# A change to a kernel

A Trainium2 kernel in Tile. Each change is traced through the code before it is run; then its result is given, and at the end why.

## The inputs

From the reference program:

~~~python
D_MODEL = 1024
BATCH = 1
SEQ = 128
DEPTH = 1
DEC_BATCH = 1
DEC_SEQ = 512
PAST_LEN = 128
GRID_W = 64
EPS = 1e-6
CONV_W = 3
N_BRANCH = 4
D_A = 256
H_B = 4
DK_B = 64
DV_B = 64
DQK_B = H_B * DK_B
D_B = H_B * DV_B
HGRN_CHUNK = 32
H_C = 4
HD_C = 64
D_C = H_C * HD_C
NA_ROWS = 8
NA_COLS = 16
NA_QCB = NA_COLS
NA_KCB = 2 * NA_COLS
G_D = 4
D_D = 256
CHUNK_D = 128
D_FF = 2816
IN_SIZES = (D_A, D_A, D_A, DQK_B, DQK_B, DQK_B, D_B, D_B, D_C, D_C, D_C, D_D, D_D)
W_IN = sum(IN_SIZES)
IN_SPLITS = tuple(int(s) for s in np.cumsum(IN_SIZES)[:-1])
kernel_name = 'hybrid_gated_mixers_diffusion_step'
_drawn_inputs = setup_inputs
def setup_inputs(seed: int = 0) -> dict:
    key = jax.random.key(seed)
    ks = jax.random.split(key, 32)
    f32 = jnp.float32
    D = D_MODEL
    def nrm(i, shape, scale):
        return jax.random.normal(ks[i], shape, f32) * scale
    return {
        'x_prompt': nrm(0, (BATCH, SEQ, D), 1.0),
        'x_sample': nrm(1, (DEC_BATCH, DEC_SEQ, D), 1.0),
        'cache_k': nrm(2, (DEC_BATCH, DEPTH, H_C, PAST_LEN, HD_C), 1.0),
        'cache_v': nrm(3, (DEC_BATCH, DEPTH, H_C, PAST_LEN, HD_C), 1.0),
        'state_hgrn': nrm(4, (DEC_BATCH, DEPTH, 2, H_B, DK_B, DV_B), 0.5),
        'c': nrm(5, (DEC_BATCH, D), 1.0),
        'c_ctx': nrm(6, (D,), 1.0),
        'norm1_g': 1.0 + nrm(7, (DEPTH, D), 0.05),
        'norm2_g': 1.0 + nrm(8, (DEPTH, D), 0.05),
        'w_ada': nrm(9, (DEPTH, D, 6 * D), 0.5 * D ** -0.5),
        'b_ada': nrm(10, (DEPTH, 6 * D), 0.01),
        'w_in': nrm(11, (DEPTH, D, W_IN), D ** -0.5),
        'conv_a_w': nrm(12, (DEPTH, CONV_W, D_A), CONV_W ** -0.5),
        'conv_a_b': nrm(13, (DEPTH, D_A), 0.01),
        'hgrn_lb': nrm(14, (DEPTH, 2, DQK_B), 0.5),
        'hgrn_norm_g': 1.0 + nrm(15, (DEPTH, D_B), 0.05),
        'na_rpb': nrm(16, (DEPTH, H_C, 2 * NA_ROWS - 1, 2 * NA_COLS - 1), 0.1),
        'gmlp_norm_g': 1.0 + nrm(17, (DEPTH, D_D), 0.05),
        'gmlp_ws': nrm(18, (DEPTH, G_D, CHUNK_D, CHUNK_D), CHUNK_D ** -0.5),
        'gmlp_b': 1.0 + nrm(19, (DEPTH, G_D, CHUNK_D), 0.05),
        'w_br_a': nrm(20, (DEPTH, D_A, D), D_A ** -0.5),
        'w_br_b': nrm(21, (DEPTH, D_B, D), D_B ** -0.5),
        'w_br_c': nrm(22, (DEPTH, D_C, D), D_C ** -0.5),
        'w_br_d': nrm(23, (DEPTH, D_D, D), D_D ** -0.5),
        'w_gate': nrm(24, (DEPTH, D, N_BRANCH * D), D ** -0.5),
        'b_gate': nrm(25, (DEPTH, N_BRANCH * D), 0.01),
        'w_o': nrm(26, (DEPTH, D, D), D ** -0.5),
        'w_up': nrm(27, (DEPTH, D, 2 * D_FF), D ** -0.5),
        'ffn_conv_w': nrm(28, (DEPTH, CONV_W, 2 * D_FF), CONV_W ** -0.5),
        'ffn_conv_b': nrm(29, (DEPTH, 2 * D_FF), 0.01),
        'w_down': nrm(30, (DEPTH, D_FF, D), D_FF ** -0.5),
        'final_norm_g': 1.0 + nrm(31, (D,), 0.05),
    }
def setup_inputs(seed=0):
    import zlib
    import numpy as np
    out = dict(_drawn_inputs(seed))
    spreads = {}
    factors = {'cache_k': 5.01,
     'cache_v': 4.28,
     'state_hgrn': 8.0,
     'norm2_g': 3.999,
     'b_ada': 3.288,
     'conv_a_b': 47.643,
     'hgrn_norm_g': 8.0,
     'na_rpb': 64.0,
     'gmlp_norm_g': 6.602,
     'gmlp_b': 6.509,
     'b_gate': 8.0,
     'ffn_conv_b': 8.0}
    for name, (base, spread) in spreads.items():
        noise = np.random.default_rng([zlib.crc32(name.encode()), seed]).standard_normal(out[name].shape)
        drawn = base * np.exp(spread * noise) if base else spread * noise
        out[name] = __import__('jax').numpy.asarray(drawn.astype(out[name].dtype))
    for name, factor in factors.items():
        out[name] = (out[name] * factor).astype(out[name].dtype)
    return out
~~~

## The kernel

This version passes the check below. Parts that the changes do not touch are left out, as marked.

~~~python
from contextlib import ExitStack
import numpy as np
import concourse.bass as bass
import concourse.tile as tile
from concourse import mybir
from concourse._compat import with_exitstack
F32 = mybir.dt.float32
F32R = mybir.dt.float32r
U8 = mybir.dt.uint8
AF = mybir.ActivationFunctionType
ALU = mybir.AluOpType
AX = mybir.AxisListType
P = 128
HD = [4, 5, 2.1, 7, 2.2, 1.4, 1.5, 5, 2.0, 2, 11]
OUTS = 1
NPAIR = 22
BRIDGE = 4
LORD = "0 8 w00 w10 w20 1 9 2 10 3 11 w01 w11 w21 4 5 12 13"
BOOT = """
sq0 sq1 sc0a sc0b tu0a scv tu0b xo0a. sc1a sq2 bada tu1a warm24 xo0b xo1a sq3 sc1b lbs tu1b sc2a sq4
sc2b tu2a xo1b tu2b ad0 xo2a. sc3a sc3b xo2b. tu3a sc4a ad8 ev0 wh0a sc4b tu4a xo3a tr0 ev8. xo4a. tr8
rd0 tu4b rd8 md0 wh2a tu3b warm8 md8 xo4b hh0 ad1 wl2a xo3b. ev1 m20HH hm0 m00HH wh1a tr1 ad9 rd1 wl0a
m20LH ev9. m10HH wl1a ad2 tr9 ev2. md1 m00LH rd9 m10LH hl0 ad10 md9 tr2 m00HL ev10 hh1 m10HL rd2 tr10
md2 ad3 rd10 md10 m20HL hh2 hm1 m01LH m21LH m21HH hl1 m11LH ev3. m12HH wh0b m12LH hm2 m21HL wh1b m01HL
wl0b m11HL wh2b m02HH m22HH wl1b m22LH m11HH hl2 ad11 tr3 ev11. wl2b m02LH m02HL m22HL rd3 tr11 md3 adj2
rd11 md11 hh3 m12HL evj2 m01HH trj2 adj6 exp hm3 rdj2 hl3 m23HH m03HH m13LH evj6 m13HL m03HL mdj2 trj6
lb m03LH adj3 rdj6 sig mdj6 m23HL evj3 m13HH trj3 m23LH hh4 rdj3 adj7 mdj3 hh5 m24LH evj7 m04LH trj7
m24HH rdj7 hm4. hm5 m25LH m15HH m05LH mdj7 m05HH w3h m14LH hl5 m04HH m25HH hl4 m15LH hh6 m05HL m25HL w3l
m14HL m04HL hh7 m26HH m16HH hm6 m26LH m06HH hm7. m07LH hl6 m07HH m17HH m27HH hl7 m06HL m06LH m16HL m27HL
# ... lines 30 to 36 stand in the diff
TS = 512
HC = 320
D = 1024
EPS = 1e-6
DFF = 2816
NFF = DFF // P
OFF = dict(ax=0, ab=256, ac=512, q=768, ff=1024, fb=1280, i=1536, g=1792,
           cq=2048, ck=2304, cv=2560, du=2816, dv=3072)
SECTIONS = ["ff", "fb", "q", "i", "g", "dv", "du", "ck", "cq", "cv", "ac", "ax", "ab"]
C_C, C_BADA, C_N1, C_N2 = 0, 16, 64, 72
C_CAW, C_CAB, C_LB, C_HN, C_GN, C_BG = 80, 86, 88, 92, 94, 96
PREV = [(0, 320, 1), (320, 511, 321), (512, 639, 513)]
NEXT = [(1, 320, 0), (320, 512, 319), (513, 640, 512)]
@with_exitstack
def tile_step(ctx: ExitStack, tc: tile.TileContext, a: dict, outs: list, dbg=None):
    nc = tc.nc
    y_prompt, y_sample, o_ck, o_cv, o_st = outs
    PSUM = bass.MemoryType.PSUM
    const = ctx.enter_context(tc.tile_pool(name="const", bufs=1))
    big = ctx.enter_context(tc.tile_pool(name="big", bufs=1))
    wp = ctx.enter_context(tc.tile_pool(name="wp", bufs=3))
    rp = ctx.enter_context(tc.tile_pool(name="rp", bufs=3))
    gp = ctx.enter_context(tc.tile_pool(name="gp", bufs=4))
    dram = ctx.enter_context(tc.tile_pool(name="dram", bufs=1, space=bass.MemoryType.DRAM))
    sp = ctx.enter_context(tc.tile_pool(name="sp", bufs=2))
    psg = ctx.enter_context(tc.tile_pool(name="psg", bufs=2, space=PSUM))
    psm = ctx.enter_context(tc.tile_pool(name="psm", bufs=4, space=PSUM))
    now = [0.0]
    jobs = []
    busy = [False]
    def pe(us):
        now[0] += us
    def step(j):
        try:
            j[0] = now[0] + (next(j[1]) or 0.0) * j[2]
        except StopIteration:
            jobs.remove(j)
    def tick(us):
        now[0] += us
        if busy[0]:
            return
        busy[0] = True
        for j in list(jobs):
            if j[0] <= now[0]:
                step(j)
        busy[0] = False
    def start(gen, delay=0.0, slack=1.0):
        jobs.append([now[0] + delay, gen, slack])
    def drain(done):
        busy[0] = True
        while not done():
            assert jobs
            for j in list(jobs):
                step(j)
            now[0] += 1.0
        busy[0] = False
    cnt = [0]
    def nm(s):
        cnt[0] += 1
        return f"{s}_{cnt[0]}"
    def region(tag, shape, dt=F32):
        return big.tile(shape, dt, tag=tag, name=nm(tag))
    def pm():
        return psm.tile([P, 512], F32, tag="m", name=nm("m"))
    def pg():
        return psg.tile([P, 2, 512], F32, tag="g", name=nm("g"))
    fixed, boot = [False], [True]
    class Ordered:
        def __init__(self, eng, flag=fixed):
            self.eng, self.flag = eng, flag
        def __getattr__(self, name):
            f = getattr(self.eng, name)
            def call(*args, **kw):
                r = f(*args, **kw)
                return tc.keep_in_program_order(r) if self.flag[0] else r
            return call if self.flag[0] or self.flag is fixed else f
    ten, vec, pool = [Ordered(e, boot) for e in (nc.tensor, nc.vector, nc.gpsimd)]
    act, mm = Ordered(nc.scalar, boot).activation, ten.matmul
    ovec, opool, oact = Ordered(nc.vector), Ordered(nc.gpsimd), Ordered(nc.scalar).activation
    def dump(name, ap):
        if dbg is not None and name in dbg:
# ... lines 118 to 157 left out
                wraw[i] = rp.tile([P, 8, P], F32, tag="raw", name=nm("raw"))
# ... lines 159 to 179 left out
    def ada_cols(fs, tag, homes, gap, last):
# ... lines 181 to 191 left out
        for f in fs:
# ... lines 193 to 215 left out
            while "hgrn_out" in R and "hgrn_done" not in R:
# ... lines 217 to 244 left out
        raw = rp.tile([P, kt, P], F32, tag="raw", name=nm("raw"))
# ... lines 246 to 263 left out
        raw = rp.tile([P, nk, nc_], F32, tag="raw", name=nm("raw"))
# ... lines 265 to 296 left out
    R = {}
# ... lines 298 to 357 left out
    def hgrn():
# ... lines 359 to 361 left out
        at = region("MG0", [P, 2, 10, P])
# ... lines 363 to 497 left out
        while "g_done" not in R:
# ... lines 499 to 592 left out
    def attn():
        while "yd" not in R:
# ... lines 595 to 778 left out
    def tok_tile(sec, kh, w):
        if kh == 0:
            g0, g1 = pg(), pg()
            R[sec + "_ps"] = [g0[:, 0, :], g0[:, 1, :], g1[:, 0, :], g1[:, 1, :], pm()]
# ... lines 783 to 860 left out
    def g_operands():
        while "cg" not in R:
# ... lines 863 to 868 left out
        while "ya" not in R:
# ... lines 870 to 878 left out
        for i, x, t, key in ((7, a21, "F", "scores"), (5, a22, "X1", "yc"), (6, a11, "X0", "yc")):
            while key not in R:
# ... lines 881 to 899 left out
        r = [rp.tile([P, 10, P], F32, tag="raw", name=nm("raw"))]
        r.append(region("G", [P, 10, P]) if p_ % 2 else rp.tile([P, 10, P], F32, tag="raw", name=nm("raw")))
# ... lines 902 to 987 left out
            gb = gw[p_, "gt", 1] = gp.tile([P, T], F32, tag="gt", name=nm("gb"))
            gprod(b1, p_, 1, True)
            oact(b3 if q >= 0 else ga[:, 0:HC], b1, AF.Copy)
        if q >= 0:
            g_sig(q, 1, gw[q, "gt", 1], gw[q, "gt", 1])
            g_merge(q, 1, g_branch(q, 1))
            if PAIRS[q] in ((0, 3), (1, 3)):
                n_, t, y = ("yb", "E", ybd) if PAIRS[q][0] == 0 else ("yc", "A", ycd)
                R[n_] = region(t, [P, 2, 2, T], F32R)
                pool.dma_start(R[n_], y)
        if not inner:
            return
        if nx:
            g_a(n, r[n])
        gprod(b3, p_, 2, q < 0)
        if q < 0:
            g_split(3, gx["t3"][0])
            ovec.tensor_tensor(ga[:, 0:HC], b3, ga[:, 0:HC], ALU.add)
        g_sig(p_, 0, ga[:, 0:HC], b3 if q >= 0 else ga[:, 0:HC])
        gprod(b1, p_, 6, False)
        oact(gb[:, 0:HC], b1, AF.Copy)
        if nx:
            g_sums(n, r[n])
        b2 = pm()[:, 0:HC]
        gprod(b2, p_, 5, True)
        if nx:
            g_b(n)
        gprod(b1, p_, 7, False)
        oact(gb[:, HC:T], b1, AF.Copy)
        pb = g_branch(p_, 0)
        ovec.tensor_tensor(gb[:, HC:T], b2, gb[:, HC:T], ALU.subtract)
        if nx:
            g_c(n, r[n])
            if n + 1 < GPAIR:
                r[n + 1] = gp_load(n + 1)
        gprod(b1, p_, 4, False)
        g_sig(p_, 0, ga[:, HC:T], b1)
        gprod(b2, p_, 3, False)
        g_merge(p_, 0, pb)
        ovec.tensor_tensor(gb[:, 0:HC], b2, gb[:, 0:HC], ALU.subtract)
    def g_first(r):
        drain(lambda: "ada39" in R)
        g_a(0, r[0])
        g_sums(0, r[0])
        g_b(0)
        g_c(0, r[0])
        return r
    def g_all(r):
        drain(lambda: "gx3" in R)
        r[1] = gp_load(1)
        fixed[0] = True
        for p_ in range(GPAIR + 1):
            if p_ == GPAIR:
                fixed[0] = False
                for j in range(GATES + 1, GATES + 3):
                    ld[j] = units[j][0]()
                    rd[j] = units[j][1](ld[j])
            g_pair(p_, r)
        for n in range(0, 8, 2):
            mh.append(region(MHT[n // 2], [P, 2, 2, T], F32R))
            x = merged[n // 4][:, n % 4:n % 4 + 2, :]
            act(mh[-1][:, 0], x, AF.Copy)
            vec.tensor_tensor(mh[-1][:, 1], x, mh[-1][:, 0].bitcast(F32), ALU.subtract)
    if GPAIR:
        GATES = len(units)
        units.append((lambda: {0: gp_load(0)}, g_first, g_all))
    x2 = []
    hh = []
    st2 = const.tile([P, 16], F32, name="st2")
    wo = {}
    def wo_tile(nh, kk_, w):
        if (nh, kk_) == (0, 0):
            start(up_early(), 1)
            drain(lambda: "ada39" in R)
            grows["g1"] = gain_load(0, "F")
            xr0 = region("X0", [P, 2560])
            xr1 = region("X1", [P, 2560])
            xr2 = region("G", [P, 1280])
            x2.extend([xr0[:, 0:1024], xr0[:, 1024:2048], xr1[:, 0:1024], xr1[:, 1024:2048],
                       xr2[:, 0:1024]])
            for t in range(5):
                pool.dma_start(x2[t], xsrc[t])
            g0, g1, m0 = pg(), pg(), pm()
            wo["acc"] = [m0, g0[:, 0, :], g1[:, 0, :], g0[:, 1, :], g1[:, 1, :]]
        wo[kk_] = w
        if nh == 1 and kk_ < 3:
            return
        for t in range(5):
            m = pm() if nh == 1 else wo["acc"][t]
            for q in (range(4) if nh == 1 else (kk_,)):
                for k in (2 * q, 2 * q + 1):
                    for i, (hx, hw) in enumerate(((0, 0), (0, 1), (1, 0))):
                        mm(m, mh[k // 2][:, hx, k % 2, t * P:(t + 1) * P], wo[q][:, hw, k % 2, :],
                           start=(k == 0 and i == 0), stop=(k == 7 and i == 2))
                    tick(0.65)
            if kk_ < 3:
                continue
            v = 0 if t < 4 else 1
            tmp = gp.tile([P, 512], F32, tag="gt", name=nm("wt"))
            cs = slice(nh * 512, nh * 512 + 512)
            vec.tensor_tensor(tmp, m, grows["g1"][:, v, cs], ALU.mult)
            xs = x2[t][:, cs]
            vec.tensor_tensor(xs, xs, tmp, ALU.add)
            if nh == 1:
                start(norm2(t))
                tick(0)
    x2d = dram.tile([5, P, D], F32, name="x2d")
    def norm2(t):
        if not hh:
            hh.append(region("XH", [P, 4, 4, HC], F32R))
            hh.append(region("XL0", [P, 2, 4, HC], F32R))
            hh.append(region("C", [P, 2, D]))
            hh.append(region("XL1", [P, 2, 4, HC]))
        nc.sync.dma_start(x2d[t], x2[t])
        xn = hh[2][:, t % 2, :]
        act(xn, x2[t], AF.Square, accum_out=st2[:, t:t + 1])
        rstd(st2[:, 8 + t:9 + t], st2[:, t:t + 1], 1, 1.0 / D)
        vec.tensor_scalar(xn, x2[t], st2[:, 8 + t:9 + t], None, ALU.mult)
        if t == 2:
            hh.append(region("X0", [P, 2, 4, HC]))
        yield HD[3]
        v = 0 if t < 4 else 1
        t0, t1 = t * P, (t + 1) * P
        parts = [(c, max(t0, c * HC) - c * HC, min(t1, (c + 1) * HC) - c * HC, max(t0, c * HC) - t0,
                  min(t1, (c + 1) * HC) - t0) for c in range(2) if max(t0, c * HC) < min(t1, (c + 1) * HC)]
        for q in range(2):
            m = pm()
            for k in range(4):
                ten.transpose(m[:, k * P:(k + 1) * P], xn[:, (q * 4 + k) * P:(q * 4 + k + 1) * P],
                                    ident)
            pe(0.43)
            for (c, c0, c1, i0, i1) in parts:
                f = hh[3 + c][:, q]
                for k in range(4):
                    kk_ = q * 4 + k
                    sc, bi = modt[:, 32 + kk_, v:v + 1], modt[:, 24 + kk_, v:v + 1]
                    if q == 0 or t > 2:
                        act(f[:, k, c0:c1], m[:, k * P + i0:k * P + i1], AF.Identity, scale=sc, bias=bi)
                    else:
                        vec.tensor_scalar(f[:, k, c0:c1], m[:, k * P + i0:k * P + i1], sc, bi,
                                          ALU.mult, ALU.add)
                if c == 0:
                    w = hh[0][:, 2 * q:2 * q + 2]
                elif q == 1:
                    w = hh[1][:, 0:2]
                else:
                    continue
                act(w[:, 0, :, c0:c1], f[:, :, c0:c1], AF.Copy)
                vec.tensor_tensor(w[:, 1, :, c0:c1], f[:, :, c0:c1], w[:, 0, :, c0:c1].bitcast(F32),
                                  ALU.subtract)
        R["n2_%d" % t] = True
    for nh in range(2):
        for kk_ in range(4):
            plain(lambda nh=nh, kk_=kk_: rows(a["w_o"][nh, kk_], 2, 512,
                                              "MG0" if (nh, kk_) == (1, 0) else None),
                  lambda w, nh=nh, kk_=kk_: wo_tile(nh, kk_, w))
    actd = dram.tile([NPAIR, P, T + 1], F32, name="actd")
    fx = {}
    up = {}
    def up_load(p_):
        r = []
        for h in range(2):
            if h == 1 and p_ % 2 == 1:
                r.append(region("G", [P, 2, 4, P]))
            else:
                r.append(rp.tile([P, 2, 4, P], F32, tag="raw", name=nm("raw")))
            nc.sync.dma_start(r[h], a["w_up"][p_, h])
        return r
    def unit(p_, i):
        tag = None if p_ % 2 else ("MG1" if p_ == 0 else "MG0", "E", "C")[i]
        if tag is None:
            return wp.tile([P, 5, 4, P], F32R, tag="w", name=nm("w"))
        return region(tag, [P, 5, 4, P], F32R)
    def up_ah(p_, raw):
        w = up[p_, "A"] = unit(p_, 0)
        oact(w[:, 0:2], raw, AF.Copy)
    def low_dma(w, x):
        oact(w, x, AF.Copy, scale=-1.0)
        opool.dma_start(w, x, accum_op=ALU.add)
    def up_al(p_, raw):
        w = up[p_, "A"]
        ovec.tensor_tensor(w[:, 2:4], raw, w[:, 0:2].bitcast(F32), ALU.subtract)
    def sums(p_):
        if "S" not in fx:
            fx["S"] = region("F", [P, 5, 4, P])
        return fx["S"]
    upd = dram.tile([6, P, 5, 4, P], F32, name="upd")
    def up_early():
        x = region("XH", [P, 5, 8, P])
        ra, r1, r2 = x[:, 0], x[:, 3], x[:, 4]
        r3 = region("XL1", [P, 8, P])
        rb = region("H", [P, 8, P])
        for r, p_, h in ((r2, 2, 0), (r3, 3, 0), (ra, 0, 0), (rb, 0, 1), (r1, 1, 0)):
            nc.sync.dma_start(r, a["w_up"][p_, h].rearrange("p a b c -> p (a b) c"))
        flat = lambda v: v.rearrange("p a b c -> p (a b) c")
        def part(hi, lo, v):
            act(hi, v, AF.Copy)
            vec.tensor_tensor(lo, v, hi.bitcast(F32), ALU.subtract)
        yield UE[0]
        for r, tag, i in ((r2, "XL0", 0), (r3, "C", 1)):
            w = region(tag, [P, 4, 4, P], F32R)
            part(flat(w[:, 0:2]), flat(w[:, 2:4]), r)
            nc.sync.dma_start(upd[i][:, 0:4], w.bitcast(F32))
            yield UE[1]
        for p_, r, tag in ((0, ra, "MG1"), (1, r1, "S0")):
            w = up[p_, "A"] = region(tag, [P, 4, 4, P], F32R)
            part(flat(w[:, 0:2]), flat(w[:, 2:4]), r)
            yield UE[1]
        s = x[:, 1:3].rearrange("p a b c -> p (a b) c")
        q = [s[:, 4 * i:4 * i + 4] for i in range(4)]
        for p_, r, o in ((0, ra, rb), (1, r1, ra)):
            b11, b21, b22, b12 = r[:, 0:4], r[:, 4:8], o[:, 0:4], o[:, 4:8]
            vec.tensor_tensor(q[0], b11, b12, ALU.add)
            vec.tensor_tensor(q[1], q[0], b22, ALU.add)
            vec.tensor_tensor(q[2], b12, b22, ALU.add)
            yield UE[1]
            vec.tensor_tensor(q[3], q[1], b21, ALU.add)
            if p_ == 0:
                nc.sync.dma_start(ra, a["w_up"][1, 1].rearrange("p a b c -> p (a b) c"))
            b, c = [region(t, [P, 5, 4, P], F32R) for t in ("XL1", "XL0")]
            part(flat(b[:, 0:2]), flat(b[:, 2:4]), s[:, 0:8])
            part(b[:, 4], c[:, 4], q[2])
            nc.sync.dma_start(upd[2 + 2 * p_], b.bitcast(F32))
            yield UE[1]
            for i, v in enumerate((q[3], b22)):
                part(c[:, i], c[:, 2 + i], v)
            nc.sync.dma_start(upd[3 + 2 * p_], c.bitcast(F32))
            yield UE[2]
        R["early"] = True
    def up_back(p_, u, w, i, n):
        up[p_, u] = w
        pool.dma_start(w[:, 0:n], upd[i][:, 0:n])
    def up_sums(p_, r, part):
        s = sums(p_)
        (b11, b21), (b22, b12) = [[x[:, i] for i in range(2)] for x in r]
        if part == 0:
            ovec.tensor_tensor(s[:, 0], b11, b12, ALU.add)
            ovec.tensor_tensor(s[:, 1], s[:, 0], b22, ALU.add)
            ovec.tensor_tensor(s[:, 2], b12, b22, ALU.add)
        else:
            ovec.tensor_tensor(s[:, 3 + p_ % 2], s[:, 1], b21, ALU.add)
    def up_b(p_):
        s = sums(p_)
        b = up[p_, "B"] = unit(p_, 1)
        c = up[p_, "C"] = unit(p_, 2)
        oact(b[:, 0:2], s[:, 0:2], AF.Copy)
        oact(b[:, 4], s[:, 2], AF.Copy)
        return b, c
    def up_bl(p_):
        s, b, c = sums(p_), up[p_, "B"], up[p_, "C"]
        ovec.tensor_tensor(b[:, 2:4], s[:, 0:2], b[:, 0:2].bitcast(F32), ALU.subtract)
        ovec.tensor_tensor(c[:, 4], s[:, 2], b[:, 4].bitcast(F32), ALU.subtract)
    def up_c(p_, r):
        c = up[p_, "C"]
        for i, x in enumerate((sums(p_)[:, 3 + p_ % 2], r[1][:, 0])):
            oact(c[:, i], x, AF.Copy)
            low_dma(c[:, 2 + i].rearrange("p b c -> p (b c)"), x.rearrange("p b c -> p (b c)"))
    def prod(o, p_, i, first, part=None):
        u, ih, il = PROD[i]
        wh = up[p_, u][:, ih]
        wl = up[p_, "C" if i == 7 else u][:, il]
        xh_, xl_ = fx["x"][i]
        for k in range(4) if part is not None else ():
            for j, (w, x) in enumerate(((wl, xh_),) if part else ((wh, xh_), (wh, xl_))):
                mm(o, w[:, k, :], x[:, k, :], start=(first and not part and k == 0 and j == 0),
                   stop=(part == 1 and k == 3), skip_group_check=True)
                tick(0.147)
        for k in range(4) if part is None else ():
            for j, (w, x) in enumerate(((wh, xh_), (wh, xl_), (wl, xh_))):
                mm(o, w[:, k, :], x[:, k, :], start=(first and k == 0 and j == 0),
                   stop=(k == 3 and j == 2), skip_group_check=True)
            tick(0.44)
    def up_start(p_):
        if p_ == 2 or p_ == 3:
            up[p_, "b"] = [pm()[:, 0:HC], None]
        else:
            g = pg()
            up[p_, "b"] = [g[:, 0, 0:HC], g[:, 1, 0:HC]]
        if p_ >= BRIDGE:
            prod(up[p_, "b"][0], p_, 1, True)
            first_copy(p_)
        b3 = up[p_, "b3"] = pm()[:, 0:HC]
        if p_ >= BRIDGE:
            prod(b3, p_, 2, True)
        else:
            for part in range(2):
                prod(up[p_, "b"][0], p_, 1, True, part)
                prod(b3, p_, 2, True, part)
        if p_ < BRIDGE - 1:
            first_copy(p_)
            first_sum(p_)
    def first_copy(p_):
        s1 = up[p_, "s1"] = gp.tile([P, HC], F32, tag="gt", name=nm("s1"))
        oact(s1, up[p_, "b"][0], AF.Copy)
    def first_sum(p_):
        ovec.tensor_tensor(ubuf(p_, 0)[:, 1:1 + HC], up[p_, "b3"], up[p_, "s1"], ALU.add)
    UW = 642
    def ubuf(p_, i):
        key = ("MG1", "X0")[i] + "u"
        if key not in fx:
            fx[key] = region(key[:-1], [P, 2560])
            for j in range(4):
                z = fx[key][:, UW * j:UW * j + 1]
                opool.memset(z, 0.0)
                if j < 3:
                    opool.memset(fx[key][:, UW * j + TS + 1:UW * j + TS + 2], 0.0)
        o = UW * (p_ % 3)
# ... lines 1295 to 1426 left out
        for p_ in range(BRIDGE):
# ... lines 1428 to 1437 left out
        for p_ in range(NPAIR + 1):
# ... lines 1439 to 1452 left out
    def actk(nh, k):
        if k < 2:
            if nh == 0:
# ... lines 1456 to 1470 left out
    acc = {}
# ... lines 1472 to 1479 left out
    def down_prep(nh, kk_, pr):
# ... lines 1481 to 1488 left out
        for k in (2 * kk_, 2 * kk_ + 1):
            i = (nh * NFF + k) % 8
            s = fx["s"][i]
            hl = [s[:, 0, :], s[:, 1, :]]
            high = act(hl[0], actk(nh, k), AF.Copy)
            if nh == 0 and kk_ in (1, 2):
                tc.keep_in_program_order(high)
            vec.tensor_tensor(hl[1], actk(nh, k), hl[0].bitcast(F32), ALU.subtract)
            sl.append(hl)
        return w, sl
    def down_tile(nh, kk_, ws):
        if (nh, kk_) == (0, 3):
            x2[0:2] = [x2r("X0")[:, 0:1024], x2r("X0")[:, 1024:2048]]
            x2[4] = x2r("G")[:, 0:1024]
        if (nh, kk_) == (0, 10):
# ... lines 1504 to 1506 left out
        if kk_ == 0:
            if nh == 0:
                g0, g1, m0 = pg(), pg(), pm()
                acc[0] = [g0[:, 0, :], g0[:, 1, :], g1[:, 0, :], g1[:, 1, :], m0]
            else:
                ms = [pm(), pm(), pm()]
                g0, g1 = pg(), pg()
                acc[1] = ms + [g0[:, 0, :], g1[:, 0, :], pm()]
        batch = [ws]
        if nh == 1 and kk_ >= 8:
            acc.setdefault("hold", []).append(ws)
            if kk_ < 10:
                return
            batch = acc["hold"]
        last = kk_ == 10
        for t in range(5):
            halves = ((0, 256), (256, 512)) if nh == 1 and t == 4 else ((0, 512),)
            for c0, c1 in halves:
                for bi, (w, sl) in enumerate(batch):
                    for k in range(2):
                        for i, (hx, hw) in enumerate(((0, 0), (0, 1), (1, 0))):
                            mm(acc[nh][t + c0 // 256][:, 0:c1 - c0], sl[k][hx][:, t * P:(t + 1) * P], w[:, hw, k, c0:c1],
                               start=(kk_ == 0 and k == 0 and i == 0),
                               stop=(last and bi == len(batch) - 1 and k == 1 and i == 2))
                        tick(0.65 * (c1 - c0) / 512)
                if last:
                    down_out(nh, t, c0, c1)
    def down_out(nh, t, c0, c1):
        v = 0 if t < 4 else 1
        cs = slice(nh * 512 + c0, nh * 512 + c1)
        tmp = gp.tile([P, 512], F32, tag="gt", name=nm("dt"))[:, 0:c1 - c0]
        vec.tensor_tensor(tmp, acc[nh][t + c0 // 256][:, 0:c1 - c0], grows["g2"][:, v, cs], ALU.mult)
# ... lines 1539 to 1542 left out
        if nh == 0:
# ... lines 1544 to 1562 left out
    for nh in range(2):
        for kk_ in range(11):
            units.append((lambda nh=nh, kk_=kk_: rows(a["w_down"][nh, kk_], 2, 512, None, False),
                          lambda pr, nh=nh, kk_=kk_: down_prep(nh, kk_, pr),
                          lambda w, nh=nh, kk_=kk_: down_tile(nh, kk_, w)))
# ... lines 1568 to 1834 left out
~~~

## The check

Each version is built for the chip and then run in the instruction-level simulator with its race detector on. The run must end, and the outputs must be finite and agree with the reference within bounds. A version can fail by a data race, a semaphore race, a deadlock, NaN or inf, wrong values, a read of memory that it has not written, or a refusal by the build. The simulator fills memory that was never written with NaN and refuses most reads of bytes that still belong to an earlier tile. Tile gives a tile its slot at its first write; tiles of one tag take their slots in the order in which the code first writes them, while other ready work may be reordered; a deadlock over slots is found when the kernel is built. The race detector takes semaphore waits and drains, with what follows from them, as order. Queue order serves between TensorE's matmuls and transposes, except in the row-tile case below; on another engine it does not order a compute instruction's write after an earlier compute instruction's read, whatever the distance. It also counts as data races, when nothing orders them, two engines on one PSUM bank and 32-partition quadrant, reads included; two matmuls from different row tiles of one tiling mode into one bank and quadrant; and two Pool instructions in which different Q7 cores both read or both write the same 16 partitions, the cores being counted from each operand's start partition. A wait on an engine's compute instruction covers its earlier compute instructions. Most reads of SBUF or PSUM bytes last written under another tensor's name are refused, padding included.

## Change 1, to the kernel above

~~~diff
--- before.py
+++ after.py
@@ -30,7 +30,7 @@
 m17LH m07HL m15HL m17HL m16LH m14HH m24HL m26HL m27LH
 """.split()
 WARM = 100
-UE = [5, 3, 9]
+UE = [5, 3, 11]
 NPL = 2
 LOWD = ("ac", "ax", "ab", "d")
 T = 640
~~~

### Trace

1. The diff has one hunk. `UE = [5, 3, 9]` becomes `UE = [5, 3, 11]`. `UE[2]` is yielded only in `up_early`, after each `nc.sync.dma_start(upd[3 + 2 * p_], c.bitcast(F32))`. No operand, shape or bank changes; the emission order of that generator against other jobs may change. The tags it touches are XH, XL1, XL0, C, MG1, S0 and H.

2. The clock: `step` sets `j[0] = now[0] + yield * slack`, and `tick` runs jobs whose time has come, in list order. `wo_tile(0,0)` calls `start(up_early(), 1)`. Its `drain(lambda: "ada39" in R)` finds the key already set, because `g_first` drained on it. Take now = 0 there. Each `tick(0.65)` is one step. For nh = 0, each kk_ gives 5*2 = 10 ticks, 6.5 us, so four tiles end at 26.0. For nh = 1, kk_ < 3 returns without a tick, then each t gives 8 ticks, 5.2 us.

3. `up_early` by hand: loads at 1.3 (yield 5); r2 at 6.5; r3 at 9.75; ra at 13.0; r1 at 16.25; p_=0 sums at 19.5; p_=0 `b`, `c` at 22.75; the two `c` parts and their DMA at 26.0, the last tick of nh = 0. Then `UE[2]` applies for the first time.

4. `norm2(0)` starts after t = 0 of nh = 1, at 26.0 + 5.2 = 31.2, and `tick(0)` runs its first part: it writes only `hh[2]` (tag C), whose older tile was last used at 9.75. It yields `HD[3]` = 7, due 38.2, and runs at tick 59, 38.35.

5. Old value 9: p_=1 sums due 35.0, run at tick 54 = 35.1; the next part is due 38.1 and also runs at tick 59 = 38.35. `up_early` is earlier in `jobs`, so `region(t, ...) for t in ("XL1", "XL0")` and `part(flat(b[:, 0:2]), ...)` are emitted before the second part of `norm2(0)`. XL1 order: b of p_=1, then `hh[3]`.

6. New value 11: p_=1 sums due 37.0, run at tick 57 = 37.05; next part due 40.05, run at tick 62 = 40.3. The second part of `norm2(0)` stays at 38.35. XL1 order is now `hh[3]`, then b of p_=1. The order of first writes on that tag has flipped.

7. Does the flip only delay b? In `norm2(0)`, `f = hh[3 + c][:, q]` with c = 0 is the XL1 tile, and `w = hh[0][:, 2 * q:2 * q + 2]` is the XH tile. `act(w[:, 0, :, c0:c1], f[:, :, c0:c1], AF.Copy)` reads XL1 and first writes the new XH. The old XH tile is `x` of `up_early`, holding `s` and `ra`. It is still read at 40.3 by `part(flat(b[:, 0:2]), flat(b[:, 2:4]), s[:, 0:8])`, and later by the parts of `q[3]` and `b22`.

8. Closing the loop: the new XH needs `x` released; `x` needs the part that writes b; b needs the XL1 slot; XL1 is held by `hh[3]` until its readers finish; those readers include the copies into the new XH. The tag `big` pool has `bufs=1`, so no second slot exists. Reordering of ready work does not help, since tiles of a tag keep their code order.

9. Could the old version have had the same cycle through XH? There, `norm2(0)` was also emitted before the final reads of `x` (41.6). Those reads write `c` in XL0, already placed, and depend on nothing from `norm2(0)`; b already held XL1. The scheduler can run them first, so that suspicion closes.

10. XL0: c of p_=1 at 40.3 precedes the first write of `hh[1]`, which needs c = 1 and q = 1, at t = 2, started at 41.6 and due 48.6 or later. C: `norm2(1)` at 36.4 only writes its second half. These close.

11. Time added between units or by other jobs' `pe` lies in lines left out; about 2 us before `norm2(0)` starts would restore the order. The printed ticks show none. No wrong-byte access comes earlier, as Tile orders each slot. The forecast is a cycle over the XL1 and XH slots, found at build.

Verdict before the run: it deadlocks (chance of passing: 14 in 100).

### Result

The version deadlocked.

~~~text
DeadlockException: Deadlock detected!
Tile MG1_596_6492 (needed by I-6493, InstMemset from kernel.py::110) is waiting for a slot of tag 'MG1' of pool 'big' (bufs=1); all of that tag's slots are held by MG1_549_6060.
Tile H_798_9429 (needed by I-9430, InstDMACopy from kernel.py::189) is waiting for a slot of tag 'H' of pool 'big' (bufs=1); all of that tag's slots are held by H_790_9363.
Tile raw_624_6794 (needed by I-6795, InstDMACopy from kernel.py::1154) is waiting for a slot of tag 'raw' of pool 'rp' (bufs=3); all of that tag's slots are held by raw_614_6650, raw_615_6652, raw_619_6695.
Tile C_611_6620 (needed by I-6621, InstDMACopy from kernel.py::1219) is waiting for a slot of tag 'C' of pool 'big' (bufs=1); all of that tag's slots are held by C_568_6204.
Tile XL1_575_6286 (needed by I-6288, InstActivation from kernel.py::1184) is waiting for a slot of tag 'XL1' of pool 'big' (bufs=1); all of that tag's slots are held by XL1_569_6205.
Tile XH_566_6202 (needed by I-6266, InstActivation from kernel.py::1135) is waiting for a slot of tag 'XH' of pool 'big' (bufs=1); all of that tag's slots are held by XH_542_5985.
Tile G_631_6896 (needed by I-6897, InstDMACopy from kernel.py::1154) is waiting for a slot of tag 'G' of pool 'big' (bufs=1); all of that tag's slots are held by G_620_6697.
If the tiles on a line above must be live at the same time, raise bufs= for their tag or give some of them another tag.
  line 1832, in kernel: nc = build(arrays)
  line 1826, in build: with tile.TileContext(nc) as tc:
~~~

## Trying a fix

Steps 6 to 8 found it: XL1_575 is the p_=1 `b`, XL1_569 is `hh[3]`, XH_566 is `hh[0]` and XH_542 is `x`. The repair must make `norm2` wait for `b` explicitly, keeping `UE[2]` at 11.

~~~diff
--- before.py
+++ after.py
@@ -1107,4 +1107,6 @@
             hh.append(region("X0", [P, 2, 4, HC]))
         yield HD[3]
+        while "early_b1" not in R:
+            yield 0.3
         v = 0 if t < 4 else 1
         t0, t1 = t * P, (t + 1) * P
@@ -1208,4 +1210,5 @@
             part(flat(b[:, 0:2]), flat(b[:, 2:4]), s[:, 0:8])
             part(b[:, 4], c[:, 4], q[2])
+            R["early_b%d" % p_] = True
             nc.sync.dma_start(upd[2 + 2 * p_], b.bitcast(F32))
             yield UE[1]
~~~

At tick 62 `up_early` writes `b` and `c[:, 4]`, sets the key, and `norm2(0)` follows in the same tick, so XL1 and XL0 are first written in the safe order. This precedes `norm2(2)`, which starts at tick 64 and reuses the same half of `hh[2]`. The last reads of `x` then need nothing from `norm2`. The risk is later work in left-out lines that falls at another moment. Chance of passing: 85 in 100.

The patched version passed the check.

The pass confirms that `b` written before `hh[3]` breaks the cycle; it was not run on a chip, and the tick numbers were not measured. The patch cures the fault for the check, and `UE[2]` stays 11. It holds back the second half of `norm2(0)`. "The repair must make `norm2` wait for `b` explicitly" is too strong: `HD[3]` at 9 would also place it after `b`. The wait could stand after the transposes too.

## Why change 1 failed

The rule is the check's: Tile gives a slot at a tile's first write, and tiles of one tag keep their order in the code. The single slot is the code's, `bufs=1` of pool `big`. With 9, `b` of `p_ == 1` and the second half of `norm2(0)` fell due at one tick, and only the earlier place of `up_early` in `jobs` put `b` first. With 11 the second half of `norm2(0)` came first: `b` then waited for the slot of `hh[3]`, some of whose readers write the new XH, and that tile waited for `x`, which the parts that write `b` and later parts still read.

On a chip. The build stops while the instructions are being ordered, so no program exists and nothing reaches a chip.

The trace in hindsight. Steps 6 to 8 decided it, and the message bears them out. Step 6 is false in "run at tick 62 = 40.3": in the failing version `norm2(0)` calls `pe(0.43)` twice at 38.35, so the clock is 39.21 and the part runs at tick 61, at 40.51. Only in the patched version, where `norm2(0)` still waits, is it tick 62 at 40.3. Step 9's "(41.6)" is 41.81 for the same reason. Step 7's and step 10's "at 40.3" are both 40.51, and step 10's "started at 41.6 and due 48.6" is 42.46 and 49.46. Step 4 is false in "writes only `hh[2]`": the first part also writes `st2` and `x2d`, neither of which is on a tag of the cycle. None of these changes an order. Step 11's doubt about left-out time is settled: the instruction that waits for the XL1 slot is numbered after the one that waits for XH, so the flip did take place.

To carry over. When a delay constant shifts a generator against others sharing one-slot tags, recompute which first writes swap on each tag, counting every `pe` call. Then follow the held tile's readers to see whether they need a slot the waiting job must free.
